# A change to a kernel

A Trainium2 kernel in raw Bass. Each change is traced through the code before it is run; then its result is given, and at the end why.

## The inputs

From the reference program:

~~~python
D_MODEL = 1024
BATCH = 1
SEQ = 1024
DEPTH = 2
N_MIXERS = 2
N_LRU_LAYERS = (DEPTH + N_MIXERS - 1) // N_MIXERS
N_RWKV_LAYERS = DEPTH // N_MIXERS
D_RNN = 1280
LRU_BLOCKS = 10
LRU_BLOCK = D_RNN // LRU_BLOCKS
CONV_WIDTH = 4
LRU_C = 8.0
LRU_MIN_RAD = 0.9
LRU_MAX_RAD = 0.999
RW_HEAD = 64
RW_HEADS = D_MODEL // RW_HEAD
LORA_DECAY = 64
LORA_AAA = 64
LORA_MV = 32
LORA_GATE = 160
N_SHIFT_MIX = 6
RW_GN_EPS = 64e-5
D_FF = ((8 * D_MODEL // 3 + 255) // 256) * 256
D_PLE = 256
RMS_EPS = 1e-6
_first_inputs = first_inputs
_narrow_inputs = first_inputs
DEPTH_2 = 1
CONV_WIDTH_2 = D_MODEL
CONV_SIZE = 31
SSM_WIDTH = D_MODEL // 2
SSM_GROUP = 16
SSM_GROUPS = SSM_WIDTH // SSM_GROUP
SSM_STATE = 64
DT_MIN = 0.001
DT_MAX = 0.1
LN_EPS = 1e-5
IN_SPLITS = (2 * CONV_WIDTH_2, CONV_WIDTH_2, SSM_WIDTH, SSM_WIDTH, D_MODEL, D_MODEL)
IN_WIDTH = sum(IN_SPLITS)
IN_OFFSETS = [int(v) for v in np.cumsum(IN_SPLITS)[:-1]]
_drawn_inputs = setup_inputs
def setup_inputs(seed=0):
    out = dict(first_inputs(seed))
    for name, value in second_inputs(seed + 1).items():
        if name != "x":
            out[name + "_2"] = value
    return out
def setup_inputs(seed=0):
    import zlib
    import numpy as np
    out = dict(_drawn_inputs(seed))
    spreads = {}
    factors = {'conv_b_2': 5.302,
     'conv_ln_gain_2': 3.648,
     'conv_ln_bias_2': 8.0,
     'ssm_lambda_re_2': 64.0,
     'ssm_lambda_im_2': 40.872,
     'ssm_log_dt_2': 44.208,
     'ssm_b_re_2': 57.296,
     'ssm_b_im_2': 58.672,
     'ssm_c_re_2': 58.928,
     'ssm_c_im_2': 56.64,
     'b_ssm_glu_2': 61.1,
     'post_norm_gain_2': 3.592}
    for name, (base, spread) in spreads.items():
        noise = np.random.default_rng([zlib.crc32(name.encode()), seed]).standard_normal(out[name].shape)
        drawn = base * np.exp(spread * noise) if base else spread * noise
        out[name] = jnp.asarray(drawn.astype(out[name].dtype))
    for name, factor in factors.items():
        out[name] = (out[name] * factor).astype(out[name].dtype)
    return out
~~~

## The kernel

This version passes the check below. Parts that the changes do not touch are left out, as marked.

~~~python
import numpy as np
import concourse.bass as bass
from concourse import mybir
from contextlib import ExitStack
P = 128
T = 1024
HALF = 512
D = 1024
DT = D // P
RNN = 1280
RT = RNN // P
FF = 2816
FT = FF // P
FF_GROUPS = (5, 5, 4, 4, 4)
# ... lines 15 to 42 left out
class Signal:
    def __init__(self, name, sem, base):
        self.name, self.sem, self.base = name, sem, base
    def at(self, n):
# ... lines 47 to 63 left out
class Chain:
    def __init__(self, eng, done, start=0):
        self.eng, self.done, self.start, self.n = eng, done, start, 0
    def __call__(self, inst):
        self.n += 1
        inst.then_inc(self.done.sem, 1)
        self.eng.wait_ge(self.done.sem, self.done.at(self.start + self.n))
def build(nc, A, out, stop=None, start=None):
    fp32, r32 = mybir.dt.float32, mybir.dt.float32r
# ... lines 73 to 75 left out
    with ctx:
        def sb(name, shape, dt=fp32, c=ctx):
            return c.enter_context(nc.sbuf_tensor(name, shape, dt))
# ... lines 79 to 85 left out
        def stage(f):
            def run(*args, **kwargs):
                made_in.append([])
                f(*args, **kwargs)
                for name in made_in.pop():
                    s = signals.pop(name)
                    semaphores.append((s.sem, s.base))
# ... lines 93 to 125 left out
        def after(name, n):
            s = sig(name)
            return s.sem, s.at(n)
        def tick(name, by=1):
            return sig(name).sem, by
# ... lines 131 to 137 left out
        def project(count, strips, scalar=None, vector=None, pool=None, own=(), vector_alone=None,
# ... lines 139 to 141 left out
            def split_hi(act, s, i):
                kt = strips[s][2]
                act.wait_ge(raw_in[s].sem, raw_in[s].at(16 * (i + 1)))
                act.wait_ge(mm_done[s].sem, mm_done[s].at(i))
                act.activation(whi[s][:, 0:kt, :], wraw[s][:, 0:kt * P].rearrange("p (k n) -> p k n", n=P),
                               ACT.Copy).then_inc(hi_done[s].sem, 1)
            def split_lo(pl, s, i):
                kt = strips[s][2]
                pl.wait_ge(hi_done[s].sem, hi_done[s].at(i + 1))
                pl.tensor_tensor(wlo[s][:, 0:kt, :], wraw[s][:, 0:kt * P].rearrange("p (k n) -> p k n", n=P),
                                 whi[s][:, 0:kt, :].bitcast(fp32), ALU.subtract).then_inc(lo_done[s].sem, 1)
# ... lines 153 to 160 left out
            with nc.Block() as block:
                @block.sync
                def _(sp):
                    def step(i, last):
                        for s in range(ns):
                            w, at, kt = strips[s][:3]
                            sp.wait_ge(lo_done[s].sem, lo_done[s].at(i))
# ... lines 168 to 171 left out
                def _(act):
# ... lines 173 to 178 left out
                    def step(i, last):
                        for s in range(ns):
                            if scalar is not None:
                                act.wait_ge(mm_done[s].sem, mm_done[s].at(i + 1))
# ... lines 183 to 199 left out
                def _(pe):
# ... lines 201 to 210 left out
                    def first_pair():
                        for k in range(max(strips[s][2] for s in range(ns))):
                            for s in range(ns):
                                if k == 0:
                                    pe.wait_ge(lo_done[s].sem, lo_done[s].at(1))
                                if s in fed:
                                    pe.wait_ge(feed.ready.sem, feed.ready.at(k + 1))
                                if k < strips[s][2]:
                                    tile(s, k)
                    def step(i, last):
                        for s in range(ns):
                            pe.wait_ge(lo_done[s].sem, lo_done[s].at(i + 1))
                            pe.wait_ge(ps_free[s].sem, ps_free[s].at(i))
# ... lines 224 to 235 left out
                def _(dve):
# ... lines 237 to 239 left out
                    if vector is not None:
                        def step(i, last):
                            for s in range(ns):
                                dve.wait_ge(mm_done[s].sem, mm_done[s].at(i + 1))
# ... lines 244 to 253 left out
        class Norm(Feed):
# ... lines 255 to 259 left out
            def scalar_before(self, act):
                for k in range(DT):
                    if k >= 4:
                        act.wait_ge(*after("norm_sum", k // 2 - 1))
                    act.activation(self.sq[:, k % 4, :], self.src[:, k, :], ACT.Square).then_inc(*tick("norm_sq"))
            def scalar(self, act):
                act.wait_ge(*after("norm_sum", DT // 2))
                act.activation(self.rms, flat[2], ACT.Ln, bias=eps[:, 0:1]).then_inc(*tick("norm_log"))
                act.wait_ge(*after("norm_log", 1))
                act.activation(self.rms, self.rms, ACT.Exp, scale=-0.5).then_inc(*tick("norm_root"))
                if self.keep is None:
                    for k in range(DT):
                        act.wait_ge(*after("norm_x", k + 1))
                        act.activation(self.xh[:, k, :], self.xn[:, k % 2, :], ACT.Copy).then_inc(*tick("norm_hi"))
# ... lines 274 to 296 left out
            def pool(self, pl):
                if self.keep is None:
                    for k in range(DT):
                        pl.wait_ge(*after("norm_hi", k + 1))
                        pl.tensor_tensor(self.xl[:, k, :], self.xn[:, k % 2, :], self.xh[:, k, :].bitcast(fp32),
                                         ALU.subtract).then_inc(*tick("norm_lo"))
# ... lines 303 to 306 left out
        class Split(Feed):
# ... lines 308 to 313 left out
            def scalar(self, act):
                if self.src is not None:
                    act.wait_ge(*after("split_in", 16))
                for k in range(self.n):
                    act.activation(self.xh[:, k, :], self.x[:, k, :], ACT.Copy).then_inc(*tick("split_hi"))
# ... lines 319 to 334 left out
        def add_to_residual(kt, w, col, xh, xl, bias=None, feed=None):
# ... lines 336 to 350 left out
        class Flow:
# ... lines 352 to 354 left out
            def strip(self, w, kt):
                self.strips.append((w, kt))
                self.turn_of.append(self.extra())
                return len(self.strips) - 1
# ... lines 359 to 361 left out
            def load(self, sp, upto):
                while self.next_load <= min(upto, len(self.strips) - 1):
                    n = self.next_load
                    w, kt = self.strips[n]
                    if n >= 2:
                        sp.wait_ge(*after("w_lo", n - 1))
                    sp.dma_start(wraw[n % 2][:, 0:kt * P], w).then_inc(*tick(f"w_in_{n % 2}", 16))
                    self.next_load += 1
            def hi(self, act, upto):
                while self.next_hi <= min(upto, len(self.strips) - 1):
                    n = self.next_hi
                    kt = self.strips[n][1]
                    act.wait_ge(*after(f"w_in_{n % 2}", 16 * (n // 2 + 1)))
                    if n >= 3:
                        act.wait_ge(*after("w_mm", n - 2))
                    act.activation(whi[n % 3][:, 0:kt, :], wraw[n % 2][:, 0:kt * P].rearrange("p (k n) -> p k n", n=P),
                                   ACT.Copy).then_inc(*tick("w_hi"))
                    self.next_hi += 1
            def lo(self, pl, upto):
                while self.next_lo <= min(upto, len(self.strips) - 1):
                    n = self.next_lo
                    kt = self.strips[n][1]
                    pl.wait_ge(*after("w_hi", n + 1))
                    pl.tensor_tensor(wlo[n % 3][:, 0:kt, :], wraw[n % 2][:, 0:kt * P].rearrange("p (k n) -> p k n", n=P),
                                     whi[n % 3][:, 0:kt, :].bitcast(fp32), ALU.subtract).then_inc(*tick("w_lo"))
                    self.next_lo += 1
# ... lines 388 to 398 left out
            def begin(self, pe, n):
                pe.wait_ge(*after("w_lo", n + 1))
                self.enter(pe, self.turn_of[n])
            def product(self, pe, n, k, xh, xl):
                kt, a = self.strips[n][1], self.turn_of[n] % 4
                for wp, xp in ((whi, xh), (whi, xl), (wlo, xh)):
                    for h in range(2):
                        mm = pe.matmul(ps[a][:, h, :], wp[n % 3][:, k, :], xp[:, h * HALF:(h + 1) * HALF],
                                       start=(k == 0 and wp is whi and xp is xh), stop=(k == kt - 1 and wp is wlo))
                if k == kt - 1:
                    mm.then_inc(*tick("w_mm"))
            def whole(self, pe, n, xs):
                self.begin(pe, n)
                for k in range(self.strips[n][1]):
                    self.product(pe, n, k, *xs[k])
# ... lines 414 to 426 left out
        class Operand:
# ... lines 428 to 434 left out
            def scalar(self, act, m):
# ... lines 436 to 438 left out
                act.activation(self.rms if m == 0 else self.sq, H[:, m, :], ACT.Square).then_inc(*tick("x_sq"))
            def vector(self, dve, m):
# ... lines 441 to 445 left out
                if m > 0:
                    dve.tensor_tensor(self.rms, self.rms, self.sq, ALU.add).then_inc(*tick("sum_done"))
# ... lines 448 to 460 left out
            def scalar_norm(self, act):
                act.wait_ge(*after("norm_sum", self.z + 1))
                act.activation(self.rms, flat[self.turn % 4], ACT.Ln, bias=eps[:, 0:1]).then_inc(*self.W.out(self.turn))
                act.wait_ge(*self.W.freed(self.turn))
                act.activation(self.rms, self.rms, ACT.Exp, scale=-0.5).then_inc(*tick("rms"))
            def vector_norm(self, dve):
                dve.wait_ge(*after("rms", self.z + 1))
            def scaled(self, dve, dst, n):
                dve.wait_ge(*after("w_mm", n + 1))
# ... lines 470 to 473 left out
        class FeedForward:
            def __init__(self, W, l, X, Z, hid, room):
# ... lines 476 to 481 left out
                for g, size in enumerate(FF_GROUPS):
                    at = sum(FF_GROUPS[:g])
# ... lines 484 to 496 left out
            def emit(self, block, starts):
                W, X, Z, first, at_in, at_out = self.W, self.X, self.Z, self.first, self.at_in, self.at_out
                at_gate, at_proj = self.at_gate, self.at_proj
                hh, hl, p, ph, pl_, gate, up = self.hh, self.hl, self.p, self.ph, self.pl_, self.gate, self.up
# ... lines 501 to 505 left out
                def _(sp):
# ... lines 507 to 509 left out
                    sp.dma_start(p, A["pT"][self.l]).then_inc(*tick("p_in", 16))
# ... lines 511 to 536 left out
                def _(act):
# ... lines 538 to 543 left out
                    for g, size in enumerate(FF_GROUPS):
                        for i, (a, b) in enumerate(at_in[g]):
                            W.hi(act, a + 3)
                            act.wait_ge(*W.freed(W.turn_of[a]))
                            act.activation(gate, gate, ACT.Silu).then_inc(*tick("gate_act"))
                            W.hi(act, b + 3)
                            if g == 0 and i == 1:
                                act.wait_ge(*after("p_in", 16))
                                act.activation(ph, p, ACT.Copy).then_inc(*tick("p_hi"))
                            if g > 0:
                                act.wait_ge(*after("w_mm", at_out[g - 1][-1] + 1))
                            act.wait_ge(*after("hid", first[g] + i + 1))
                            act.activation(hh[:, i, :], up, ACT.Copy).then_inc(*tick("hid_hi"))
                        for m, n in enumerate(at_out[g]):
                            W.hi(act, n + 3)
# ... lines 559 to 562 left out
                    for m in range(DT):
                        act.wait_ge(*W.freed(W.turn_of[at_gate[m]]))
                        act.activation(mix[m % 2], mix[m % 2], ACT.Sigmoid).then_inc(*tick("gate_act"))
                        W.hi(act, at_proj[m] + 3)
                @block.gpsimd
                def _(pl):
                    W.lo(pl, at_in[0][0][0] + 2)
                    for g, size in enumerate(FF_GROUPS):
                        for i, (a, b) in enumerate(at_in[g]):
                            W.lo(pl, b + 3)
                            if g == 0 and i == 1:
                                pl.wait_ge(*after("p_hi", 1))
                                pl.tensor_tensor(pl_, p, ph.bitcast(fp32), ALU.subtract).then_inc(*tick("p_lo"))
                            pl.wait_ge(*after("hid_hi", first[g] + i + 1))
                            pl.tensor_tensor(hl[:, i, :], up, hh[:, i, :].bitcast(fp32), ALU.subtract)\
                              .then_inc(*tick("hid_lo"))
                        W.lo(pl, at_out[g][-1] + 3)
                    W.lo(pl, at_proj[-1] + 3)
                @block.vector
                def _(dve):
# ... lines 583 to 586 left out
                    for g, size in enumerate(FF_GROUPS):
                        for i, (a, b) in enumerate(at_in[g]):
                            j = first[g] + i
                            dve.wait_ge(*after("hid", j))
                            X.scaled(dve, gate, a).then_inc(*W.out(W.turn_of[a]))
                            dve.wait_ge(*after("hid_lo", j))
                            X.scaled(dve, up, b).then_inc(*W.out(W.turn_of[b]))
                            dve.wait_ge(*after("gate_act", j + 1))
                            dve.wait_ge(*W.freed(W.turn_of[b]))
                            dve.tensor_tensor(up, up, gate, ALU.mult).then_inc(*tick("hid"))
                        for m, n in enumerate(at_out[g]):
                            t = W.turn_of[n]
                            dve.wait_ge(*after("w_mm", n + 1))
# ... lines 600 to 604 left out
                    for m in range(DT):
# ... lines 606 to 608 left out
                        elif m == 1:
# ... lines 610 to 612 left out
                        Z.scaled(dve, t, at_gate[m]).then_inc(*W.out(W.turn_of[at_gate[m]]))
                        dve.wait_ge(*after("gate_act", FT + m + 1))
                        dve.wait_ge(*after("w_mm", n + 1))
# ... lines 616 to 622 left out
        def wide_room(c, l):
            xh, xl = (sb(f"flow{l}_{n}", [P, DT, T], r32, c) for n in ("xh", "xl"))
            hh, hl = (sb(f"flow{l}_{n}", [P, max(FF_GROUPS), T], r32, c) for n in ("hh", "hl"))
            rms = sb(f"flow{l}_rms", [P, 2, T], fp32, c)
            sq = sb(f"flow{l}_sq", [P, T], fp32, c)
            gate, up = (sb(f"flow{l}_{n}", [P, T], fp32, c) for n in ("gate", "up"))
            return xh, xl, hh, hl, rms, sq, gate, up
        @stage
        def second_ffn():
            with ExitStack() as c:
                xh, xl, hh, hl, rms, sq, gate, up = wide_room(c, 1)
                p = sb("ple_p", [P, PLE_T, T], fp32, c)
                ph, pl_ = (sb(f"ple_{n}", [P, PLE_T, T], r32, c) for n in ("ph", "pl"))
                W = Flow()
                X = Operand(W, 0, "norm_ffn1", xh, xl, rms[:, 0, :], sq[:, :])
                Z = Operand(W, 1, "norm_ple1", xh, xl, rms[:, 1, :], sq[:, :])
                F = FeedForward(W, 1, X, Z, (hh, hl), (p[:, :, :], ph[:, :, :], pl_[:, :, :], gate[:, :], up[:, :]))
                with nc.Block() as block:
                    F.emit(block, True)
                F.passed()
                W.passed()
# ... lines 644 to 668 stand in the diff
                    if n > 0:
                        gate_turns.append((W.extra(), W.extra()))
                    if n < RT:
# ... lines 672 to 686 stand in the diff
                    @block.sync
                    def _(sp):
                        sp.dma_start(par[:, :], A["params"]).then_inc(*tick("par_in", 16))
                        W.load(sp, 0)
                        for k in range(DT):
                            sp.dma_start(H[:, k, :], A["xT"][:, k, :]).then_inc(*tick(f"h_in_{k}", 16))
                            if k == 1:
                                W.load(sp, 1)
                                sp.dma_start(const[:, :, :], A["consts"][:, 0:3, :]).then_inc(*tick("const_in", 16))
                        for n in range(RT):
                            if n >= 2:
                                sp.wait_ge(*after("lru_mm", n - 1))
# ... lines 699 to 705 stand in the diff
                            pe.wait_ge(*after(f"gw_in_{n % 2}", 32 * (n // 2 + 1)))
                            pe.wait_ge(*after("conv", 4 * n + 4))
                            for j, t in enumerate(gate_turns[n]):
                                W.enter(pe, t)
                                for h in range(2):
                                    mm = pe.matmul(ps[t % 4][:, h, :], gw[:, n % 2, j, :], xf[n % 2][:, h * HALF:(h + 1) * HALF],
                                                   start=True, stop=True)
                            mm.then_inc(*tick("lru_mm"))
                        def part(j, count):
                            pe.wait_ge(*after("y_lo", count - 1))
                            W.all_but_last(pe, at_out[j][:2], parts[j])
                            pe.wait_ge(*after("y_lo", count))
                            W.last(pe, at_out[j][:2], parts[j])
                            for n in at_out[j][2:]:
                                W.whole(pe, n, parts[j])
                        pe.wait_ge(*after("const_in", 16))
                        X.side_by_side(pe, at_rec[0])
                        X.tensor_norm(pe)
                        for n in range(1, RT):
# ... lines 725 to 735 stand in the diff
                            act.wait_ge(*after("lru_mm", n + 1))
                            act.wait_ge(*after("y_done", n))
                            a, b = gate_turns[n]
                            act.activation(ta, flat[a % 4], ACT.Tanh, scale=0.5, bias=col(6, n)).then_inc(*W.out(a))
                            act.activation(ti, flat[b % 4], ACT.Tanh, scale=0.5, bias=col(7, n)).then_inc(*W.out(b))
                            act.wait_ge(*W.freed(a))
                            act.activation(av, ta, ACT.Exp, scale=col(5, n), bias=col(5, n)).then_inc(*tick("lru_av"))
                            act.activation(tz, ta, ACT.Tanh, scale=col(4, n), bias=col(4, n)).then_inc(*tick("lru_tz"))
                            act.wait_ge(*after("lru_av", n + 1))
                            act.activation(e, av, ACT.Square).then_inc(*tick("lru_e"))
                            act.wait_ge(*after("lru_ee", n + 1))
# ... lines 747 to 757 stand in the diff
                            act.activation(gates[n % 2], gates[n % 2], ACT.Gelu_apprx_tanh, bias=pcol("lru_b_in", n))\
                               .then_inc(*tick("gelu"))
                        act.wait_ge(*after("prep", 3))
                        act.activation(sp8[:, 2, :], sp8[:, 1, :], ACT.Exp, scale=-1.0).then_inc(*tick("prep_exp"))
                        act.wait_ge(*after("prep", 4))
                        act.activation(sp8[:, 1, :], sp8[:, 3, :], ACT.Ln).then_inc(*tick("prep_log"))
                        act.wait_ge(*after("par_in", 16))
                        act.wait_ge(*after("eps", 1))
                        W.hi(act, 0)
                        for m in range(DT):
                            act.wait_ge(*after(f"h_in_{m}", 16))
                            X.scalar(act, m)
                            if m == 0:
                                W.hi(act, 1)
                        W.hi(act, 2)
                        X.scalar_norm(act)
                        gelu(0)
                        W.hi(act, 4)
                        for n in range(1, RT):
# ... lines 777 to 792 stand in the diff
                    @block.gpsimd
# ... lines 794 to 808 stand in the diff
                        b_in = par[:, COL["lru_b_in"] + RT:COL["lru_b_in"] + 2 * RT]
                        def table(name, j=0):
                            return par[:, COL[name] + j * RT:COL[name] + (j + 1) * RT]
                        prep = Chain(dve, sig("prep"))
                        for n, v in enumerate((RMS_EPS, GN_EPS, LN_EPS, 0.0)):
                            i = dve.memset(eps[:, n:n + 1], v)
# ... lines 815 to 841 left out
                        chain_n.append(prep.n)
                        def conv(n):
# ... lines 844 to 846 left out
                            t = W.turn_of[at_rec[n]]
                            X.scaled(dve, rec[:, 3:3 + T], at_rec[n]).then_inc(*W.out(t))
# ... lines 849 to 855 left out
                            for j in range(1, 4):
                                dve.wait_ge(*after("conv", 4 * n + j))
                                dve.scalar_tensor_tensor(out=x, in0=rec[:, j:j + T], scalar=pcol("conv_w", j * RT + n), in1=x,
                                                         op0=ALU.mult, op1=ALU.add).then_inc(*tick("conv"))
                        def recur(n):
# ... lines 861 to 864 left out
                            dve.wait_ge(*W.freed(gate_turns[n][1]))
# ... lines 866 to 868 left out
                            dve.wait_ge(*after("lru_s", n + 1))
                            dve.wait_ge(*after("lru_x", n + 1))
                            dve.scalar_tensor_tensor(out=ti, in0=ti, scalar=0.5, in1=e, op0=ALU.mult, op1=ALU.mult)\
                               .then_inc(*tick("lru_b"))
                            dve.wait_ge(*after("lru_b", n + 1))
                            dve.tensor_tensor_scan(out=ta, data0=av, data1=ti, initial=0.0, op0=ALU.mult, op1=ALU.add)\
# ... lines 875 to 884 stand in the diff
                            dve.wait_ge(*after("w_mm", n + 1))
                            if j == 0:
                                i = dve.scalar_tensor_tensor(out=H[:, m, :], in0=flat[t % 4], scalar=pcol("lru_b_out", m),
                                                             in1=H[:, m, :], op0=ALU.add, op1=ALU.add)
                            else:
                                i = dve.tensor_tensor(H[:, m, :], flat[t % 4], H[:, m, :], ALU.add)
                            i.then_inc(*W.out(t))
                        for m in range(DT):
                            dve.wait_ge(*after(f"h_in_{m}", 16))
                            X.vector(dve, m)
                        X.vector_norm(dve)
                        conv(0)
                        gate_in(0)
                        for n in range(1, RT):
# ... lines 899 to 912 stand in the diff
                    F.emit(block, False)
                F.passed()
                W.passed()
                operands_passed(3)
                passed({f"h_in_{k}": 16 for k in range(DT)})
                passed({n: RT for n in ("lru_mm", "lru_av", "lru_tz", "lru_e", "lru_ee", "lru_s", "lru_x", "lru_b", "lru_h", "y_done", "y_hi", "y_lo",
                                        "gelu", "rec_lead")})
                passed({"par_in": 16, "const_in": 16, "gw_in_0": 16 * RT, "gw_in_1": 16 * RT, "prep": chain_n.pop(), "prep_exp": 1,
                        "prep_log": 1, "eps": 1, "conv": 4 * RT})
        def store_strips(dst, stage, func, bias=None):
            def scalar(act, s, i, last):
# ... lines 924 to 929 left out
                act.wait_ge(ps_free[s].sem, ps_free[s].at(i + 1))
# ... lines 931 to 935 left out
        def rwkv():
# ... lines 937 to 944 left out
            with ExitStack() as c:
                xn = sb("rw_xn", [P, DT, T], fp32, c)
                xh = sb("rw_xh", [P, DT, T], r32, c)
                xl = sb("rw_xl", [P, DT, T], r32, c)
                hh = sb("rw_hh", [P, 2, T], r32, c)
                hl = sb("rw_hl", [P, 2, T], r32, c)
                stage_ = sb("rw_stage", [P, 2, T], fp32, c)
                with ExitStack() as c2:
                    alone(Norm(H, "norm_mix1", sb("rw_room", [P, 5, T], fp32, c2), keep=xn))
                class Mixed(Feed):
# ... lines 955 to 957 left out
                    def vector(self, dve):
                        for k in range(DT):
                            if k >= 2:
                                dve.wait_ge(*after("mix_lo", k - 1))
                            dve.tensor_tensor(stage_[:, k % 2, 1:T], xn[:, k, 0:T - 1], xn[:, k, 1:T], ALU.subtract)
# ... lines 963 to 968 left out
                    def scalar(self, act):
                        for k in range(DT):
                            act.wait_ge(*after("mix_x", k + 1))
                            act.activation(xh[:, k, :], stage_[:, k % 2, :], ACT.Copy).then_inc(*tick("mix_hi"))
                    def pool(self, pl):
                        for k in range(DT):
                            pl.wait_ge(*after("mix_hi", k + 1))
                            pl.tensor_tensor(xl[:, k, :], stage_[:, k % 2, :], xh[:, k, :].bitcast(fp32), ALU.subtract)\
# ... lines 977 to 979 left out
                def wide(w, dst, m0=0, func=ACT.Copy, bias=None, kt=DT, x=(xh, xl), mix=None):
# ... lines 981 to 984 left out
                def narrow(w, nt, func, mix):
                    def scalar(act, s, i, last):
                        act.activation(stage_[:, s, :], flat[s], func).then_inc(ps_free[s].sem, 1)
                        act.wait_ge(ps_free[s].sem, ps_free[s].at(1))
                        act.activation(hh[:, s, :], stage_[:, s, :], ACT.Copy).then_inc(*tick("lora_hi"))
                    def pool(pl, s, i, last):
                        pl.wait_ge(*after("lora_hi", s + 1))
                        pl.tensor_tensor(hl[:, s, :], stage_[:, s, :], hh[:, s, :].bitcast(fp32), ALU.subtract)\
# ... lines 993 to 995 left out
                wide(A["rkv"], rows(R_), mix=0)
                wide(A["rkv"], rows(K_), DT, mix=2)
                wide(A["rkv"], rows(V_), 2 * DT, mix=3)
                narrow(A["rw_w1"], 1, ACT.Tanh, 1)
                wide(A["rw_w2"], rows(S_), 0, ACT.Sigmoid, "rw_w0", 1, (hh, hl))
                narrow(A["rw_a1"], 1, ACT.Copy, 4)
                wide(A["rw_a2"], rows(A_), 0, ACT.Sigmoid, "rw_a0", 1, (hh, hl))
                narrow(A["rw_g1"], 2, ACT.Sigmoid, 5)
                wide(A["rw_g2"], rows(G_), 0, ACT.Copy, None, 2, (hh, hl))
            rwkv_operands(R_, K_, V_, S_, A_, QD, PC, BN, VG)
            rwkv_scan(QD, PC, VG, Y_)
            with ExitStack() as c:
# ... lines 1008 to 1014 left out
        def rwkv_operands(R_, K_, V_, S_, A_, QD, PC, BN, VG):
            with ExitStack() as c:
                heads = const[:, 2, :]
                reset = sb("op_reset", [P, T], fp32, c)
                slots = {n: sb(f"op_{n}", [P, 2, T], fp32, c) for n in ("r", "k", "v", "w", "a", "bn")}
# ... lines 1020 to 1042 left out
                with nc.Block() as block:
                    @block.sync
                    def _(sp):
                        def load(m, j, r):
                            sp.wait_ge(*after(f"op_out_{j}", 16 * 7 * r))
                            for n in src:
                                sp.dma_start(slots[n][:, j, :], src[n][ds(m, 1), :, :].rearrange("a p t -> p (a t)"))\
                                  .then_inc(*tick(f"op_in_{j}", 16))
# ... lines 1051 to 1076 left out
                    def _(pl):
                        def body(m, j, r):
                            x, part = tile_of(j), part_of(j)
# ... lines 1080 to 1083 left out
                            pl.tensor_tensor(part(1), by8(x["r"]), by8(x["p"]), ALU.mult).then_inc(*tick("op_q"))
# ... lines 1085 to 1087 left out
                            pl.tensor_tensor(part(3), by8(x["k2"]), by8(x["pi"]), ALU.mult).then_inc(*tick("op_q"))
# ... lines 1089 to 1122 left out
                    def _(dve):
                        def body(m, j, r):
                            x, part = tile_of(j), part_of(j)
# ... lines 1126 to 1152 left out
                            dve.tensor_tensor(part(2), by8(x["b"]), by8(x["pi"]), ALU.mult).then_inc(*tick("op_q"))
# ... lines 1154 to 1161 left out
        def rwkv_scan(QD, PC, VG, Y_):
            NG = 4 * DT
            LEVELS = (2, 4, 8, 16, 32)
            with ExitStack() as c:
# ... lines 1166 to 1179 left out
                X = sb("sc_X", [P, 4, P], fp32, c)
# ... lines 1181 to 1193 left out
                with nc.Block() as block:
                    @block.sync
                    def _(sp):
                        for n, name in enumerate(("mask_a", "mask_r", "mask_a", "mask_r")):
                            sp.dma_start(masks[:, n, :], A["consts"][:, CIX[name], :]).then_inc(*tick("sc_const", 16))
                        sp.dma_start(levels[:, :, :], A["consts"][:, CIX["level1"]:CIX["level1"] + 6, :])\
                          .then_inc(*tick("sc_const", 16))
                        sp.dma_start(ident2[:, :], A["scan_ident"]).then_inc(*tick("sc_const", 16))
                        sp.dma_start(flags[:, :], A["scan_flags"]).then_inc(*tick("sc_const", 16))
                        sp.dma_start(cmask[:, :], A["scan_chunks"]).then_inc(*tick("sc_const", 16))
# ... lines 1204 to 1224 left out
                with nc.Block() as block:
                    @block.sync
                    def _(sp):
                        def load(n, j):
                            sp.dma_start(ops[:, j, :, :, :].rearrange("p q j t -> p (q j t)"),
                                         QD[ds(n, 1), :, :, :, :].rearrange("a p q j t -> p (a q j t)")).then_inc(*tick(f"sc_in_{j}", 16))
                            for e in range(2):
                                for q in range(2):
                                    sp.dma_start(arp[half(e), j, q, e, :, :].rearrange("p z t -> p (z t)"),
                                                 QD[ds(n, 1), half(e), q, 0:2, :].rearrange("a p z t -> p (a z t)"))\
                                      .then_inc(*tick(f"sc_in_{j}", 16))
                            sp.dma_start(vv[:, j, :, :].rearrange("p q t -> p (q t)"),
                                         VG[ds(n, 1), :, :].rearrange("a p t -> p (a t)")).then_inc(*tick(f"sc_in_{j}", 16))
# ... lines 1238 to 1361 left out
                    def _(act):
                        def body(n, b, j, r, rb, first, last=False):
                            act.wait_ge(*after("pe_tm", n + 1))
                            act.wait_ge(*after("pe_Yi", n))
                            for q in range(2):
# ... lines 1367 to 1369 left out
                                act.activation(tm[:, q, :, :], bank[q][:, P:4 * P].rearrange("p (z f) -> p z f", z=3),
                                               ACT.Copy).then_inc(*tick("sc_tm"))
                            act.wait_ge(*after("pe_X", n + 1))
                            act.activation(X[:, :, :], four[0], ACT.Copy).then_inc(*tick("sc_X"))
                            for li in range(5):
                                act.wait_ge(*after("pe_W", 5 * n + li + 1))
                                act.wait_ge(*after("pe_YT", 5 * n + li))
                                act.activation(Wt[:, :, :], four[6], ACT.Copy).then_inc(*tick("sc_W"))
# ... lines 1378 to 1502 left out
        def rwkv_output(Y_, BN, G_, o):
            with ExitStack() as c:
                heads = const[:, 2, :]
                bn, g = (sb(f"ro_{n}", [P, DT, T], fp32, c) for n in ("bn", "g"))
                sq, rs = (sb(f"ro_{n}", [P, 2, T], fp32, c) for n in ("sq", "rs"))
                def at(t, m):
# ... lines 1509 to 1519 left out
                with nc.Block() as block:
# ... lines 1521 to 1529 left out
                    def _(pe):
                        def begin(m, j, r):
                            pe.wait_ge(*after("ro_y_in", 32))
                            pe.wait_ge(*after("ro_yc", m))
                            for h in range(2):
                                mm = pe.matmul(ps[0][:, h, :], heads, o[:, ds(m, 1), h * HALF:(h + 1) * HALF], start=True, stop=True)
                            mm.then_inc(*tick("ro_sum"))
# ... lines 1537 to 1544 left out
                    def _(act):
                        def begin(m, j, r):
                            act.wait_ge(*after("ro_yc", m + 1))
                            act.activation(sq[:, j:j + 1, :], at(o, m), ACT.Square).then_inc(*tick("ro_sq"))
# ... lines 1549 to 1556 left out
                    def _(dve):
                        def begin(m, j, r):
                            dve.wait_ge(*after("ro_sum", m + 1))
                            dve.scalar_tensor_tensor(out=at(o, m), in0=ps_tile(0), scalar=-1.0 / HEAD, in1=at(o, m),
                                                     op0=ALU.mult, op1=ALU.add).then_inc(*tick("ro_yc"))
                        def finish(m, j, r):
                            dve.wait_ge(*after("ro_root", m + 1))
                            dve.tensor_tensor(at(o, m), at(o, m), rs[:, j:j + 1, :], ALU.mult).then_inc(*tick("ro_v"))
# ... lines 1565 to 1569 left out
                            dve.tensor_tensor(at(o, m), at(o, m), at(bn, m), ALU.add).then_inc(*tick("ro_v"))
# ... lines 1571 to 1581 left out
        SU = SSM_G * SSM_H // P
        @stage
        def hybrid():
# ... lines 1585 to 1588 left out
            with ExitStack() as c:
# ... lines 1590 to 1595 left out
                def scalar(act, s, i, last):
                    if s == 0:
                        act.wait_ge(ps_free[1].sem, ps_free[1].at(i))
                        act.activation(stage[:, 0, :], flat[0], ACT.Sigmoid).then_inc(ps_free[0].sem, 1)
                def vector(dve, s, i, last):
                    if s == 1:
                        dve.wait_ge(ps_free[0].sem, ps_free[0].at(i + 1))
# ... lines 1603 to 1625 left out
                def out_strips(dsts, funcs):
                    def scalar(act, s, i, last):
# ... lines 1628 to 1630 left out
                        act.wait_ge(ps_free[s].sem, ps_free[s].at(i + 1))
# ... lines 1632 to 1651 left out
            with ExitStack() as c:
# ... lines 1653 to 1657 left out
                c2 = ExitStack()
                xh = sb("wo_xh", [P, DT, T], r32, c2)
                xl = sb("wo_xl", [P, DT, T], r32, c2)
                def keep(act, s, i, last):
                    act.activation(merged[:, ds(2 * i + s, 1), :], ps_tile(s), ACT.Copy).then_inc(ps_free[s].sem, 1)
# ... lines 1663 to 1674 left out
        def gated_product(w, kt, xh, xl, G_, merged, add, room, feed):
            g, t = room[:, 0:2, :], room[:, 2:4, :]
            def scalar(act, s, i, last):
                if not last:
                    act.wait_ge(ps_free[s].sem, ps_free[s].at(i + 1))
                    act.dma_start(g[:, s, :], G_[ds(2 * i + 2 + s, 1), :, :].rearrange("a p t -> p (a t)"))\
                       .then_inc(*tick(f"gp_in_{'AB'[s]}", 16))
            def vector(dve, s, i, last):
                dve.wait_ge(*after(f"gp_in_{'AB'[s]}", 16 * (i + 1)))
                m = ds(2 * i + s, 1)
                if add:
                    dve.tensor_tensor(t[:, s, :], flat[s], g[:, s, :], ALU.mult).then_inc(ps_free[s].sem, 1)
                    dve.wait_ge(ps_free[s].sem, ps_free[s].at(i + 1))
# ... lines 1688 to 1699 left out
        def ssm_out(y, ZS, GS, merged):
            with ExitStack() as c:
# ... lines 1702 to 1704 left out
                gate = sb("glu_gate", [P, SU, T], fp32, c)
# ... lines 1706 to 1711 left out
                with nc.Block() as block:
# ... lines 1713 to 1716 left out
                    def _(dve):
                        for k in range(SU):
                            dve.tensor_tensor(y[:, k, :], y[:, k, :], gate[:, k, :], ALU.mult).then_inc(*tick("glu_y"))
# ... lines 1720 to 1727 left out
        def conv_out(CC, ZC, GC, merged, room):
            with ExitStack() as c:
                cc = sb("ln_cc", [P, DT, T], fp32, c)
                with ExitStack() as c2:
                    sq = sb("ln_sq", [P, 2, T], fp32, c2)
                    rs = sb("ln_rs", [P, T], fp32, c2)
                    zc = sb("ln_zc", [P, DT, T], fp32, c2)
                    with nc.Block() as block:
# ... lines 1736 to 1754 left out
                        def _(dve):
                            dve.wait_ge(*after("ln_in", 16))
                            dve.wait_ge(*after("ln_mean", 1))
                            for k in range(DT):
                                dve.tensor_tensor(cc[:, k, :], cc[:, k, :], flat[2], ALU.subtract).then_inc(*tick("ln_c"))
# ... lines 1760 to 1772 left out
                        def _(act):
                            for k in range(DT):
# ... lines 1775 to 1777 left out
                                act.activation(sq[:, k % 2, :], cc[:, k, :], ACT.Square).then_inc(*tick("ln_sq"))
# ... lines 1779 to 1789 left out
        def ssm(U_, y):
            HS = SC * SSM_H
            with ExitStack() as c:
# ... lines 1793 to 1842 left out
                with ExitStack() as c2:
# ... lines 1844 to 1850 left out
                    with nc.Block() as block:
# ... lines 1852 to 1866 left out
                        def _(act):
                            n = 0
                            for z in range(2):
                                for q4 in range(SQ // 4):
                                    act.wait_ge(*after("pe_b", n + 1))
                                    act.activation(b[:, z, 4 * q4:4 * q4 + 4, :].rearrange("p q c -> p (q c)"), ps[n % 4][:, 0, :],
                                                   ACT.Copy).then_inc(*tick("sb_b"))
# ... lines 1874 to 1942 left out
        def ssm_prepare(toep, bt, cz, rot, decay8, room):
            with ExitStack() as c:
# ... lines 1945 to 1968 left out
                with nc.Block() as block:
                    @block.sync
                    def _(sp):
                        sp.dma_start(lam[:, :, :], A["ssm_lam"]).then_inc(*tick("sp_in", 16))
# ... lines 1973 to 2049 left out
                        def add(o, a, b):
                            ch(dve.tensor_tensor(o, a, b, ALU.add))
# ... lines 2052 to 2206 left out
    a["hawk_out"] = strips(v["lru_w_out"][0])
# ... lines 2208 to 2225 left out
~~~

## The check

Each version is built for the chip and then run in the instruction-level simulator with its race detector on. The run must end, and the outputs must be finite and agree with the reference within bounds. A version can fail by a data race, a semaphore race, a deadlock, NaN or inf, wrong values, a read of memory that it has not written, or a refusal by the build. The simulator fills memory that was never written with NaN and refuses most reads of bytes that still belong to an earlier tile.

## Change 1, to the kernel above

~~~diff
--- before.py
+++ after.py
@@ -644,25 +644,32 @@
                 operands_passed(2)
         @stage
         def first_layer():
-            PART = (4, 2, 4)
-            AFTER = (4, RT - 1, RT - 1)
+            PART = (5, 5)
             with ExitStack() as c:
-                xh, xl, hh, hl, rms, sq, gate, up = wide_room(c, 0)
+                xh, xl = (sb(f"flow0_{n}", [P, DT, T], r32, c) for n in ("xh", "xl"))
+                rms = sb("flow0_rms", [P, 2, T], fp32, c)
+                sq = sb("flow0_sq", [P, T], fp32, c)
                 rec = sb("hawk_rec", [P, 3 + T], fp32, c)
                 gw = sb("lru_gw", [P, 2, 2, P], fp32, c)
                 sp8 = sb("lru_sp", [P, 10, RT], fp32, c)
                 with ExitStack() as c2:
+                    raw = sb("hawk_y", [P, 10, T], fp32, c2)
                     room = sb("hawk_room", [P, 6, T], fp32, c2)
+                    gate_ring = sb("hawk_gate", [P, 2, T], fp32, c2)
+                hh, hl = (sb(f"flow0_{n}", [P, 5, T], r32, c) for n in ("hh", "hl"))
+                with ExitStack() as c2:
+                    late = sb("hawk_late", [P, 7, T], r32, c2)
                 p = sb("ple0_p", [P, PLE_T, T], fp32, c)
                 ph, pl_ = (sb(f"ple0_{n}", [P, PLE_T, T], r32, c) for n in ("ph", "pl"))
                 rows = [room[:, k, :] for k in range(6)]
                 xf, (ta, ti, av, tz), e = rows[0:2], rows[2:6], rms[:, 1, :]
-                gates = (gate[:, :], up[:, :])
+                gates = (gate_ring[:, 0, :], gate_ring[:, 1, :])
+                gate, up = (sb(f"flow0_{n}", [P, T], fp32, c) for n in ("gate", "up"))
                 W = Flow()
                 X = Operand(W, 0, "norm_mix0", xh, xl, rms[:, 0, :], sq[:, :])
                 Y = Operand(W, 1, "norm_ffn0", xh, xl, rms[:, 1, :], sq[:, :])
                 Z = Operand(W, 2, "norm_ple0", xh, xl, rms[:, 0, :], sq[:, :])
-                at_rec, at_gate, gate_turns, at_out = [], [], [], [[], [], []]
+                at_rec, at_gate, gate_turns, at_out = [], [], [], []
                 for n in range(RT + 1):
                     if n < RT:
                         at_rec.append(W.strip(A["hawk_in"][RT + n, :, :], DT))
@@ -672,15 +679,17 @@
                         at_gate.append(W.strip(A["hawk_in"][n, :, :], DT))
                     if n == 0:
                         X.plan_norm()
-                    for j in range(3):
-                        if n == (AFTER[j] if j == 0 else RT):
-                            at = sum(PART[:j])
-                            at_out[j] = [W.strip(A["hawk_out"][m, :, at * P:(at + PART[j]) * P], PART[j]) for m in range(DT)]
+                for j in range(2):
+                    at = sum(PART[:j])
+                    at_out.append([W.strip(A["hawk_out"][m, :, at * P:(at + PART[j]) * P], PART[j]) for m in range(DT)])
                 F = FeedForward(W, 0, Y, Z, (hh, hl), (p[:, :, :], ph[:, :, :], pl_[:, :, :], gate[:, :], up[:, :]))
-                def y_tile(n):
-                    return (xh[:, DT - 1, :], xl[:, DT - 1, :]) if n == RT - 1 else (hh[:, n % 5, :], hl[:, n % 5, :])
-                ys = [y_tile(n) for n in range(RT)]
-                parts = [ys[sum(PART[:j]):sum(PART[:j + 1])] for j in range(3)]
+                slots = [t[:, k, :] for t in (hh, hl) for k in range(5)]
+                raw_y = [gates[1] if n == RT - 1 else raw[:, n, :] for n in range(RT)]
+                ys = [(slots[9], late[:, 6, :])] + [(xh[:, n, :], xl[:, n, :]) for n in range(4)]
+                ys += [(slots[0], slots[1]), (slots[2], slots[3]), (slots[4], slots[5]), (slots[6], slots[7]),
+                       (slots[8], late[:, 0, :])]
+                free_y = {5: 2, 6: 4, 7: 6, 8: 8, 9: 9}
+                parts = [ys[0:5], ys[5:10]]
                 def col(j, n):
                     return sp8[:, j, n:n + 1]
                 with nc.Block() as block:
@@ -699,7 +708,7 @@
                             for j, name in enumerate(("gate_a", "gate_x")):
                                 sp.dma_start(gw[:, n % 2, j, :], A[name][n, :, :]).then_inc(*tick(f"gw_in_{n % 2}", 16))
                             W.load(sp, at_gate[n])
-                        W.load(sp, at_out[2][-1])
+                        W.load(sp, at_out[1][-1])
                     @block.tensor
                     def _(pe):
                         def lru_gates(n):
@@ -725,11 +734,16 @@
                             W.whole(pe, at_rec[n], X.xs)
                             lru_gates(n - 1)
                             W.whole(pe, at_gate[n], X.xs)
-                            if n == AFTER[0]:
-                                part(0, PART[0])
                         lru_gates(RT - 1)
-                        part(1, PART[0] + PART[1])
-                        part(2, RT)
+                        W.begin(pe, at_out[0][0])
+                        W.begin(pe, at_out[0][1])
+                        for k in range(PART[0]):
+                            pe.wait_ge(*after("y_lo", k + 1))
+                            for n in at_out[0][:2]:
+                                W.product(pe, n, k, *parts[0][k])
+                        for n in at_out[0][2:]:
+                            W.whole(pe, n, parts[0])
+                        part(1, RT)
                     @block.scalar
                     def _(act):
                         def lru_acts(n):
@@ -747,11 +761,11 @@
                             act.activation(e, e, ACT.Sqrt).then_inc(*tick("lru_s"))
                         def y_high(n):
                             act.wait_ge(*after("y_done", n + 1))
-                            if n == RT - 1:
+                            if n == 1:
                                 act.wait_ge(*after("w_mm", at_gate[-1] + 1))
-                            elif n >= 5:
-                                act.wait_ge(*after("w_mm", at_out[0][-1] + 1))
-                            act.activation(ys[n][0], gates[n % 2], ACT.Copy).then_inc(*tick("y_hi"))
+                            if n >= 5:
+                                act.wait_ge(*after("y_lo", free_y[n]))
+                            act.activation(ys[n][0], raw_y[n], ACT.Copy).then_inc(*tick("y_hi"))
                         def gelu(n):
                             t = W.turn_of[at_gate[n]]
                             act.wait_ge(*W.freed(t))
@@ -777,16 +791,17 @@
                             W.hi(act, at_rec[n] + 3)
                             lru_acts(n - 1)
                             W.hi(act, at_gate[n] + 3)
-                            y_high(n - 1)
+                            if n == RT - 1:
+                                y_high(0)
                             gelu(n)
-                            if n == AFTER[0]:
-                                for s in at_out[0]:
-                                    W.hi(act, s + 3)
+                        for n in range(1, 5):
+                            y_high(n)
                         lru_acts(RT - 1)
-                        y_high(RT - 1)
-                        for s in at_out[1]:
+                        for m, s in enumerate(at_out[0]):
                             W.hi(act, s + 3)
-                        for m, s in enumerate(at_out[2]):
+                            if m < 5:
+                                y_high(5 + m)
+                        for m, s in enumerate(at_out[1]):
                             W.hi(act, s + 3)
                             act.wait_ge(*W.freed(W.turn_of[s]))
                             Y.scalar(act, m)
@@ -794,15 +809,17 @@
                     def _(pl):
                         def y_low(n):
                             pl.wait_ge(*after("y_hi", n + 1))
-                            pl.tensor_tensor(ys[n][1], gates[n % 2], ys[n][0].bitcast(fp32), ALU.subtract).then_inc(*tick("y_lo"))
+                            pl.tensor_tensor(ys[n][1], raw_y[n], ys[n][0].bitcast(fp32), ALU.subtract).then_inc(*tick("y_lo"))
                         W.lo(pl, 4)
                         for n in range(1, RT):
                             W.lo(pl, at_gate[n] + 3)
-                            y_low(n - 1)
-                            if n == AFTER[0]:
-                                W.lo(pl, at_out[0][-1] + 3)
-                        y_low(RT - 1)
-                        W.lo(pl, at_out[2][-1] + 3)
+                        for n in range(5):
+                            y_low(n)
+                        for m, s in enumerate(at_out[0]):
+                            W.lo(pl, s + 3)
+                            if m < 5:
+                                y_low(5 + m)
+                        W.lo(pl, at_out[1][-1] + 3)
                     @block.vector
                     def _(dve):
                         lam = par[:, COL["lru_lambda"]:COL["lru_lambda"] + RT]
@@ -875,10 +892,10 @@
                                .then_inc(*tick("lru_h"))
                             dve.wait_ge(*after("lru_h", n + 1))
                             dve.wait_ge(*after("gelu", n + 1))
-                            dve.tensor_tensor(gates[n % 2], ta, gates[n % 2], ALU.mult).then_inc(*tick("y_done"))
+                            dve.tensor_tensor(raw_y[n], ta, gates[n % 2], ALU.mult).then_inc(*tick("y_done"))
                         def gate_in(n):
                             if n >= 2:
-                                dve.wait_ge(*after("y_lo", n - 1))
+                                dve.wait_ge(*after("y_done", n - 1))
                             X.scaled(dve, gates[n % 2], at_gate[n]).then_inc(*W.out(W.turn_of[at_gate[n]]))
                         def add(j, m, n):
                             t = W.turn_of[n]
@@ -899,14 +916,11 @@
                             conv(n)
                             recur(n - 1)
                             gate_in(n)
-                            if n == AFTER[0]:
-                                for m, s in enumerate(at_out[0]):
-                                    add(0, m, s)
                         recur(RT - 1)
+                        for m, s in enumerate(at_out[0]):
+                            add(0, m, s)
                         for m, s in enumerate(at_out[1]):
                             add(1, m, s)
-                        for m, s in enumerate(at_out[2]):
-                            add(2, m, s)
                             if m > 0:
                                 Y.vector(dve, m - 1)
                         Y.vector(dve, DT - 1)
~~~

### Trace

1. Hunks in order.
 - Allocation: `raw`, `room` and `gate_ring` share `c2`. Then `hh`, `hl`, `late`, `p`, `ph`, `pl_`, `gate` and `up` are allocated after those scopes close. `PART` becomes (5, 5).
 - Plan: both groups of output strips come after all `at_rec`/`at_gate` strips. `slots`, `raw_y` and `free_y` are new, and `ys` is laid out anew.
 - Sync: the last load bound is `at_out[1][-1]`.
 - Tensor: the product of part 0 is taken tile by tile on `y_lo`, then `part(1, RT)`.
 - Scalar: `y_high` gets new waits and sources, and new places in the stream.
 - Pool: `y_low` moves behind the loop, except for five calls among the output strips.
 - Vector: the product goes to `raw_y[n]`, `gate_in` waits on `y_done`, and both add loops come after `recur(RT - 1)`.

2. Addresses, in 4 KiB rows from the start of `raw`. `raw` holds rows 0-9, `room` 10-15, `gate_ring` 16-17. After the close, `hh` and `hl` take rows 0-9, so `slots[k]` is `raw[:, k, :]`. `late` has seven rows, 10-16, so `late[:, 6, :]` is `gate_ring[:, 0, :]`, that is `gates[0]`. `p`, `ph` and `pl_` follow from row 10 and `gate`, `up` after them. The reuse is deliberate: `free_y` only makes sense with it. Peak growth against a limit cannot be formed, because the outer buffers are left out.

3. Strips and turns. `at_rec[n]` is strip 2n and `at_gate[n]` is 2n+1, so `at_gate[9]` is 19; `at_out[0]` is 20-27 and `at_out[1]` is 28-35.

4. Does `gate_in` overwrite a gate row too early? For n=2 it waits for `y_done` 1, the product of tile 0, the last reader of `gates[0]`; `raw[0]` now holds the result. For n=9 it waits for 8, the product of tile 7, which used `gates[1]`. The new wait is sufficient.

5. Do the later writes into `slots` destroy raw tiles? Tile 5 writes slots 0 and 1 after `y_lo` 2, when tiles 0 and 1 have been read. Tile 6 takes 2 and 3 after 4. Tile 7 takes 4 and 5 after 6, when `raw[5]` is read. Tile 8 takes 6 and 7 after 8. Tile 9 takes slot 8 after 9, and its source is `gates[1]`. Slot 9, written for tile 0, is a raw row that no product writes. All closed by `act.wait_ge(*after("y_lo", free_y[n]))`, with the low half behind `y_hi`.

6. Does tile 1 overwrite `xh[:, 0, :]` while X is multiplied? `y_high(1)` waits for `w_mm` of `at_gate[-1] + 1` = 20, after the last X strip. Tiles 2-4 follow it on the scalar queue, and each low write follows its `y_hi`. Clean.

7. Tile 0's low half: `y_low(0)` writes `late[:, 6, :]`, which is `gates[0]`. Who uses `gates[0]` last? Tiles 0, 2, ... 8 do. For tile 8, `gelu(8)` writes it and `recur(8)` reads it in `dve.tensor_tensor(raw_y[n], ta, gates[n % 2], ALU.mult).then_inc(*tick("y_done"))`, making `y_done` 9. So the question is whether `y_low(0)` comes after `y_done` 9.

8. The waits in front of `y_low(0)`: it waits for `y_hi` 1. `y_high(0)` waits for `y_done` 1 only; its n==1 and n>=5 branches do not apply. On the scalar queue at n=9 it stands after `lru_acts(8)`, which waits for `y_done` 8, and after `W.hi(act, at_gate[n] + 3)`, and before `gelu(9)`. The last operation of `lru_acts(8)` is the Sqrt that ticks `lru_s` 9. `recur(8)` needs that `lru_s` 9, then runs `lru_b`, the scan to `lru_h`, and only then the product. So nothing in `lru_acts(8)` implies `y_done` 9.

9. Does the weight pipeline supply the order? Pool first runs `W.lo(pl, at_gate[9] + 3)`, strip 22. That needs `w_hi` 23, which needs `w_mm` 20, strip 19 finished. PE runs strip 19 after `lru_gates(8)`; its operands are X and weights. Four turns lie in each round (rec, a, b, gate), so the preceding user of its PSUM buffer is `at_gate[8]`, emptied by `gate_in(8)`, which the vector engine issues before `recur(8)`. The body of `enter` is left out, but the bank waits up to strip 19 concern turns emptied by `X.scaled`, by the Ln of `X.scalar_norm` or by the two Tanh calls, and none of these turns is emptied after the product of tile 8. Sync loads wait for `w_lo` and `lru_mm`, not for `y_done`.

10. Could a later wait on the scalar engine help? `gelu(9)` waits for `gate_in(9)`, which does follow `recur(8)`, but it comes after `y_high(0)`; `lru_acts(9)`, which waits for `y_done` 9, is later still. `y_low(0)` needs neither. The GpSimd write of `gates[0]` and the VectorE read by the product of tile 8 are thus unordered. The Trainium skill's architecture page says that engines run in parallel and synchronize only through semaphores, so elapsed matmul time does not order them. If the write wins, tile 8 is multiplied by tile 0's residue; if it loses, values are right but the pair remains a race.

11. Remaining places. Deadlock: strip 20 needs `y_lo` 5, from `y_high` 0-4; these need `y_done` up to 5 and `w_mm` 20, and stand before `W.hi` of 23, which needs `w_mm` 21. `lru_gates(9)` precedes part 0, so `lru_acts(9)` and `recur(9)` can run before the adds. No cycle appears. `late[:, 0, :]`, tile 9's low half, shares row 10 with `p`. The load of `p` follows `W.load` to strip 35, which waits for `w_lo` 34 and so `w_mm` 31 (strip 33's split), while strips 31-35 still read row 10. The lines just before that load are left out, so this is only a second suspicion.

12. Weighing. The unordered pair of steps 7-10 rests on printed lines and exists on every run for a detector that follows semaphores. Wrong values would need the pool write to win, which the long strip 19 makes less likely. The forecast is a data race between `y_low(0)` and the product of tile 8 on `gates[0]`, with the `p` load as a possible later one.

Verdict before the run: it fails with a data race (chance of passing: 9 in 100).

### Result

The version failed with a data race.

~~~text
RaceCondition: Single-core race (core 0)
READ(hawk_gate) without proper synchronization with prior op WRITE(hawk_late) which is Pool instruction #29, but this READ is only synchronized with Pool instructions through #25.
Prior Instruction I-2305 :  PL TensorTensor wait:S[signal51]>=2 out=[dt.float32r@hawk_late_set+6144:[[7168, 128], [1, 1024]]] in=[dt.float32@hawk_y_set:[[10240, 128], [1, 1024]], dt.float32@flow0_hl_set+4096:[[5120, 128], [1, 1024]]] op=AluOpType.subtract  update:S[signal35]++1
Current Instruction I-2743 : DVE TensorTensor wait:S[signal44]>=10 out=[dt.float32@hawk_y_set+8192:[[10240, 128], [1, 1024]]] in=[dt.float32@hawk_room_set+2048:[[6144, 128], [1, 1024]], dt.float32@hawk_gate_set:[[2048, 128], [1, 1024]]] op=AluOpType.mult  update:S[signal45]++1
~~~

## Trying a fix

Steps 7 to 10 found it: Pool #29 is `y_low(0)`, writing `late` at 6144, and the `hawk_gate` read stores `raw_y[8]` at 8192. Pool needs `y_done` 9 before that write. Step 11's `p` load over row 10 likely has the same slip, so it waits for strip 35.

~~~diff
--- before.py
+++ after.py
@@ -710,4 +710,5 @@
                             W.load(sp, at_gate[n])
                         W.load(sp, at_out[1][-1])
+                        sp.wait_ge(*after("w_mm", at_out[1][-1] + 1))
                     @block.tensor
                     def _(pe):
@@ -814,4 +815,5 @@
                         for n in range(1, RT):
                             W.lo(pl, at_gate[n] + 3)
+                        pl.wait_ge(*after("y_done", RT - 1))
                         for n in range(5):
                             y_low(n)
~~~

`y_done` 9 is ticked by the read in the message, so Pool's write follows it. `recur(8)` needs no Pool work placed behind the wait. The sync wait for `w_mm` 36 puts the `p` load behind the last reads of `late[:, 0, :]`; strip 35's weights are already loaded and split without strip 36, so no cycle appears. Left-out lines, total space and a further alias remain the risks, smaller than the evidence for a pass. Chance of passing: 82 in 100.

The patched version passed the check.

The run confirms that both waits together pass the check; the patched version was not run on a chip. The Pool wait cures the fault, giving up overlap of `y_low(0)` with VectorE work up to tile 8's product. A wait in `y_high(0)` would also serve. The sync wait guesses at left-out lines, was not tested alone, and holds back later sync work, weight loads included, until strip 35 is multiplied.

## Why change 1 failed

The deciding rule comes from the message: a write into reused bytes and a read of their older contents need an order between them, even when the two buffers have different names. A wait for the writer's own operand does not by itself give that order; here `y_hi` 1 does not imply `y_done` 9.

Before the change `gates` were the separate buffers `gate` and `up`, and no low half was laid over them.

On a chip the harm is possible: the architecture page says engines synchronize only through semaphores and calls unsynced access a real hazard. An early write would corrupt tile 8. Not run there.

The trace in hindsight. The forecast was right. Steps 7 to 10 decided it, and they hold. Step 12's "less likely" for the pool write winning was a guess; the message lists that write as the prior operation. Step 9 rested partly on `enter`, whose body is left out. The row-10 doubt about the `p` load in step 11 rests on left-out lines. The patched version keeps that layout but adds a wait before the load, so its pass does not show whether the doubt was founded.

To carry over. When a new buffer is laid over one from a closed scope, find the last uses of each reused row, reads and writes, and check that the first new write is ordered after their completion, by a direct wait, an explicit drain or a barrier, or through a chain of other waits. A wait for the new writer's own operand is enough only if such a chain runs through it.
